# A change to a kernel

A Trainium2 kernel in Tile. Each change is traced through the code before it is run; then its result is given, and at the end why.

## The inputs

From the reference program:

~~~python
D_MODEL = 1024
BATCH = 1
SEQ = 1024
DEPTH = 2
A_WIDTH = 512
A_CONV = 3
B_WIDTH = 512
B_CONV = 31
C_HEADS = 8
C_HEAD_DIM = 64
IDX_HEADS = 8
IDX_DIM = 32
TOPK_MAX = 256
DIFF_HEADS = 4
DIFF_HEAD_DIM = 64
NUM_BUCKETS = 32
MAX_DISTANCE = 128
N_ATTN_HEADS = C_HEADS + DIFF_HEADS
N_GROUPS = 4
EXPERTS_PER_GROUP = 8
N_EXPERTS = N_GROUPS * EXPERTS_PER_GROUP
TOP_E = 2
D_EXPERT = 512
Q_BLOCK = 128
MOE_BLOCK = 128
EPS = 1e-6
N_EVEN = (DEPTH + 1) // 2
N_ODD = DEPTH // 2
AB_SIZES = (A_WIDTH, A_WIDTH, A_WIDTH, B_WIDTH, B_WIDTH)
AB_IN = 3 * A_WIDTH + 2 * B_WIDTH
C_WIDTH = C_HEADS * C_HEAD_DIM
DIFF_QK = DIFF_HEADS * 2 * DIFF_HEAD_DIM
DIFF_V = DIFF_HEADS * 2 * DIFF_HEAD_DIM
CD_SIZES = (C_WIDTH, C_WIDTH, C_WIDTH, IDX_HEADS * IDX_DIM, IDX_DIM, IDX_HEADS, DIFF_QK, DIFF_QK, DIFF_V)
CD_IN = 3 * C_WIDTH + IDX_HEADS * IDX_DIM + IDX_DIM + IDX_HEADS + 2 * DIFF_QK + DIFF_V
kernel_name = 'hybrid_conv_sparse_diff_hmoe_trunk'
~~~

The reference program's inputs, by name, type and shape:

~~~text
x: float32 [1, 1024, 1024]
c: float32 [1, 1024]
positions: int32 [1, 1024]
rel_bias: float32 [32, 12]
norm_g: float32 [2, 2, 1024]
final_norm_g: float32 [1024]
ada_w: float32 [2, 1024, 6144]
ada_b: float32 [2, 6144]
ab_w_in: float32 [1, 1024, 2560]
ab_conv_a: float32 [1, 3, 512]
ab_conv_b: float32 [1, 31, 512]
ab_conv_b_bias: float32 [1, 512]
ab_ln_g: float32 [1, 512]
ab_ln_b: float32 [1, 512]
ab_w_out: float32 [1, 1024, 1024]
cd_w_in: float32 [1, 1024, 3368]
diff_lam: float32 [1, 4, 64]
diff_norm_g: float32 [1, 128]
cd_w_out: float32 [1, 1024, 1024]
moe_wr_g: float32 [2, 1024, 4]
moe_br_g: float32 [2, 4]
moe_wr_e: float32 [2, 1024, 32]
moe_br_e: float32 [2, 32]
moe_w_gate: float32 [2, 32, 1024, 512]
moe_w_up: float32 [2, 32, 1024, 512]
moe_w_down: float32 [2, 32, 512, 1024]
~~~

## The kernel

This version passes the check below. Parts that the changes do not touch are left out, as marked.

~~~python
import math
from contextlib import ExitStack
import numpy as np
import concourse.bass as bass
import concourse.tile as tile
from concourse import mybir
from concourse.bass import ds
F32 = mybir.dt.float32
F32R = mybir.dt.float32r
BF = mybir.dt.bfloat16
I32 = mybir.dt.int32
AF = mybir.ActivationFunctionType
OP = mybir.AluOpType
AX = mybir.AxisListType
PSUM = bass.MemoryType.PSUM
DRAM = bass.MemoryType.DRAM
P = 128
D = 1024
T = 1024
NT = T // P
KT = D // P
# ... lines 22 to 31 left out
def rd(a, off, *dims):
    return bass.AP(tensor=a.tensor, offset=a.offset + off, ap=[list(d) for d in dims])
class Trunk:
    def mark(self, name):
        pass
# ... lines 37 to 42 left out
        self.const = pool("const", 1)
        self.big = pool("big", 18)
        self.t4p = pool("t4p", 13)
        self.sm = pool("sm", 2)
# ... lines 47 to 50 left out
    def w8(self, shape, dt=F32, name="w8"):
        return self.big.tile(shape, dt, name=name, tag="w8")
    def t4(self, shape, dt=F32, name="t4"):
        return self.t4p.tile(shape, dt, name=name, tag="t4")
    def ps(self, shape=(P, 512), dt=F32, name="ps"):
        return self.psp.tile(list(shape), dt, name=name, tag="ps")
# ... lines 57 to 59 left out
        self.xt = [self.w8([P, 2, D], name="x") for _ in range(4)]
    def xi(self, i):
        return self.xt[i // 2][:, i % 2, :]
# ... lines 63 to 66 left out
        self.ident = c.tile([P, P], F32, name="ident")
        nc.vector.tensor_scalar(self.ident, io, 0.0, None, op0=OP.is_equal)
        self.ones = c.tile([P, P], F32, name="ones")
# ... lines 70 to 80 left out
        self.tokf = c.tile([P, NT], F32, name="tokf")
        nc.gpsimd.iota(self.tokf, pattern=[[P, NT]], base=0, channel_multiplier=1,
                       allow_small_or_imprecise_dtypes=True)
# ... lines 84 to 94 left out
    def rstd(self, dst, ss, n, n_el=D):
        nc = self.nc
        v = self.sm.tile([P, NT], F32, name="rv", tag="rv")[:, :n]
        y = self.sm.tile([P, NT], F32, name="ry", tag="ry")[:, :n]
        t = self.sm.tile([P, NT], F32, name="rt", tag="rt")[:, :n]
        nc.vector.tensor_scalar(v, ss, 1.0 / n_el, EPS, op0=OP.mult, op1=OP.add)
        nc.scalar.activation(y, v, AF.Sqrt)
        nc.vector.reciprocal(y, y)
        nc.vector.tensor_tensor(t, y, y, op=OP.mult)
        nc.vector.tensor_tensor(t, t, v, op=OP.mult)
        nc.vector.tensor_scalar(t, t, -0.5, 1.5, op0=OP.mult, op1=OP.add)
        nc.vector.tensor_tensor(dst, y, t, op=OP.mult)
# ... lines 107 to 115 left out
        self.cols = {}
# ... lines 117 to 126 left out
        V = self.nc.vector
# ... lines 128 to 140 left out
    def ada_steps(self, jobs, ahead=2, direct=False):
        nc = self.nc
        steps = [(l, m, h, kh) for l, m in jobs for h in range(2) for kh in range(2)]
        pend, later = {}, {}
        def load(n):
            if n >= len(steps):
                return
            l, m, h, kh = steps[n]
            t = self.w8([P, 4, 512], name="adaw")
            nc.sync.dma_start(t, rd(self.i["ada_w"], l * D * 6 * D + kh * 4 * 6 * D + m * D + h * 512,
                                    (8 * 6 * D, P), (6 * D, 4), (1, 512)))
            pend[n] = t
# ... lines 153 to 196 left out
    def gate_bcast(self, n, lo=0, width=D, part=P, tile_=None, p0=0):
        t = tile_ if tile_ is not None else self.t4([P, width], name="gb")
        self.nc.scalar.dma_start(t[p0:p0 + part], rd(self.gd, n * D + lo, (0, part), (1, width)))
        return t
    def norm_sq(self, x):
        xn = self.t4([P, D], name="xn")
        ss = self.sm.tile([P, 1], F32, name="ss", tag="ss")
        self.nc.scalar.activation(xn, x, AF.Square, accum_out=ss)
        return xn, ss
    def norm_tile(self, i, store=None, sq=None, x=None):
        nc = self.nc
        x = self.xi(i) if x is None else x
        xn, ss = sq or self.norm_sq(x)
        r = self.sm.tile([P, 1], F32, name="rs", tag="rs")
        self.rstd(r, ss, 1)
        nc.scalar.activation(xn.rearrange("p (k j) -> p j k", k=KT), x.rearrange("p (j k) -> p j k", k=KT),
                             AF.Copy, scale=r)
        if store is not None:
            (nc.scalar if i >= 6 else nc.sync).dma_start(store[i * P:(i + 1) * P, :], xn)
        return xn
    def moe_begin(self, l):
        nc = self.nc
        wr = self.t4([P, KT, 36], name="wr")
        nc.scalar.dma_start(wr[:, :, 0:4], rd(self.i["moe_wr_g"], l * D * 4, (32, P), (4, KT), (1, 4)))
        nc.scalar.dma_start(wr[:, :, 4:36], rd(self.i["moe_wr_e"], l * D * 32, (256, P), (32, KT), (1, 32)))
# ... lines 222 to 234 stand in the diff
        nc.scalar.dma_start(slots.rearrange("(p b) c -> p (b c)", p=P), ini)
        rt = self.sm.tile([P, 384], F32, name="rt", tag="sc3", bufs=1)
# ... lines 237 to 239 left out
        val = rt[:, 256:304].rearrange("p (i k c) -> p i k c", k=2, c=3)
        for k in range(2):
            for c in range(2):
# ... lines 243 to 248 stand in the diff
        m["xgs"] = [self.t4([P, D], name="xg") for _ in range(2)]
        for t in m["xgs"]:
            nc.gpsimd.memset(t, 0.0)
        self.G = self.gate_bcast(2 * l + 1)
# ... lines 253 to 259 left out
        m["xn", i] = self.norm_tile(i, m["xs"], m.pop(("sq", i)))
    def moe_tile_pe(self, i):
        nc, m = self.nc, self.mo
        hT = self.t4([P, KT, P], name="hTt")
        xn = m.pop(("xn", i))
# ... lines 265 to 278 left out
            nc.tensor.matmul(pl, lhsT=hT[:, k, :], rhs=m["wr"][:, k, :], start=(k == 0), stop=(k == KT - 1))
# ... lines 280 to 296 left out
        V = nc.vector
# ... lines 298 to 312 left out
        val = m["val"][:, i0:i1]
# ... lines 314 to 332 left out
        V.tensor_tensor(sub, lgg, bc(gm, NG), op=OP.subtract)
# ... lines 334 to 352 left out
        V.tensor_tensor(ohs, roh[0], roh[1], op=OP.add)
# ... lines 354 to 363 left out
        V.tensor_tensor(m2, m2, m1, op=OP.subtract)
# ... lines 365 to 377 left out
        pt = sm(n)
        red(pt, sub, OP.add)
        V.tensor_scalar(m1, m2, 1.0, None, op0=OP.add)
        V.tensor_tensor(pt, pt, m1, op=OP.mult)
# ... lines 382 to 385 left out
        V.scalar_tensor_tensor(di, posk, float(NE), ev, op0=OP.mult, op1=OP.add)
# ... lines 387 to 398 left out
        k, last = 0, sum(tl for _, tl, _ in m["ohs"]) - 1
        for _, tl, o in m["ohs"]:
# ... lines 401 to 404 left out
        for _, tl, o in m["ohs"]:
# ... lines 406 to 411 left out
        V = nc.vector
        m["tab"] = self.t4([P, D], name="tab")
        t = m["tab"][:, 704:708 + 4 * NE]
        br, bcol, kr = t[:, 0:NE], t[:NE, 4 * NE:4 * NE + 1], t[:, NE:2 * NE]
        mx, fc = t[:, 4 * NE + 1:4 * NE + 3], t[:NE, 4 * NE + 3:4 * NE + 4]
        row, col = self.count("first")
        V.scalar_tensor_tensor(kr, row, float(NE), self.iota_m, op0=OP.mult, op1=OP.add)
        V.scalar_tensor_tensor(fc, col, float(NE), self.col_m, op0=OP.mult, op1=OP.add)
# ... lines 420 to 425 left out
        V.tensor_tensor(br, br, self.iota_m, op=OP.add)
        V.tensor_tensor(bcol, bcol, self.col_m, op=OP.add)
# ... lines 428 to 431 left out
        V = nc.vector
        br, bcol, kr, R, kc, mx = m["rf"]
        row, col = self.count("all")
        cc = mx[:NE, 1:2]
        V.scalar_tensor_tensor(kr, row, float(NE), br, op0=OP.mult, op1=OP.add)
        V.scalar_tensor_tensor(kc, col, float(NE), bcol, op0=OP.mult, op1=OP.add)
# ... lines 438 to 452 left out
        V = nc.vector
# ... lines 454 to 456 left out
        pt = self.ps((P, 3, 3 * NE))
# ... lines 458 to 468 left out
        V = self.nc.vector
        ti = tab.bitcast(I32)
        pt = m["pt"].rearrange("p b (e c) -> p b e c", c=3)
# ... lines 472 to 476 left out
        V = nc.vector
# ... lines 478 to 482 left out
        V.tensor_tensor(nb, c, self.capr, op=OP.subtract)
        V.tensor_scalar(ti, nb, 0.0, 127.0, op0=OP.max, op1=OP.add)
        V.tensor_scalar(ti, ti, 7, None, op0=OP.arith_shift_right)
        V.tensor_copy(nb, ti)
        V.tensor_tensor_scan(inc, self.ones[:NE, :NE], nb, 0.0, op0=OP.mult, op1=OP.add)
        V.tensor_tensor(nb, inc, nb, op=OP.subtract)
        V.tensor_scalar(ot, nb, self.col_e, None, op0=OP.is_le)
        V.scalar_tensor_tensor(ot, inc, self.col_e, ot, op0=OP.is_gt, op1=OP.mult)
        V.scalar_tensor_tensor(st, nb, -128.0, self.capr, op0=OP.mult, op1=OP.add)
        V.tensor_tensor(st, st, ot, op=OP.mult)
        V.tensor_tensor(e, e, ot, op=OP.mult)
# ... lines 494 to 505 left out
    def load_expert(self, l, es):
        nc = self.nc
        G, U, W = (self.i[n] for n in ("moe_w_gate", "moe_w_up", "moe_w_down"))
        ws = [{} for _ in es]
# ... lines 510 to 528 left out
        n, ws, xT = b["n"], b["w"], b["xT"]
        if k0 == 0:
            b["ps"] = self.ps2() if n == P else self.ps()
# ... lines 532 to 562 left out
        pt = self.ps((P, 4, n))
# ... lines 564 to 570 left out
        n, ws, hT = b["n"], b["w"], b["hT"]
# ... lines 572 to 729 left out
        self.mo = None
        self.mark("combine")
        return y
    def split(self, raw, hi, lo, heavy=False):
        nc = self.nc
        nc.scalar.activation(hi, raw, AF.Copy)
        (nc.gpsimd if heavy else nc.vector).tensor_tensor(lo, raw, hi.bitcast(F32), op=OP.subtract)
# ... lines 737 to 741 left out
    def load_w(self, src, off, pitch, rows, width):
        t = self.w8([P, rows, width], name="wraw")
        self.nc.sync.dma_start(t, rd(src, off, (rows * pitch, P), (pitch, rows), (1, width)))
        return t
    def split_w(self, t, rows, width):
        hi = self.w8([P, rows, width], F32R, name="whi")
        lo = self.w8([P, rows, width], F32R, name="wlo")
        self.split(t, hi, lo, heavy=True)
        return hi, lo
    def make_hT(self, l, xns, half, hi, lo):
# ... lines 752 to 754 left out
        for k in range(KT):
# ... lines 756 to 758 left out
            pf = pt.rearrange("p q t -> p (q t)")
# ... lines 760 to 765 left out
    def load_x(self):
        self.new_x()
        for i in range(NT):
            (self.nc.sync if i % 2 else self.nc.scalar).dma_start(self.xi(i), rd(self.i["x"], i * P * D, (D, P), (1, D)))
    def conv_mixer(self):
        nc = self.nc
        V, A, PE = nc.vector, nc.scalar, nc.tensor
# ... lines 773 to 823 stand in the diff
        wb = self.c0[:, 384:508].rearrange("p (t b) -> p t b", b=4)
        wa = self.c0[:, 508:520].rearrange("p (t b) -> p t b", b=4)
        cb, lg, lb = (self.c0[:, 520 + 4 * j:524 + 4 * j] for j in range(3))
        vec = self.t4([P, 2, P], name="vec")
        A.dma_start(vec[:124, 0], rd(self.i["ab_conv_b"], 0, (P, 124), (1, P)))
        for r0, n, nm in ((0, 12, "ab_conv_a"), (12, 4, "ab_conv_b_bias"), (16, 4, "ab_ln_g"), (20, 4, "ab_ln_b")):
            A.dma_start(vec[r0:r0 + n, 1], rd(self.i[nm], 0, (P, n), (1, P)))
        pv = self.ps((P, 2, P))
        PE.transpose(pv[:, 0, :124], vec[:124, 0], self.ident[:124, :124])
# ... lines 833 to 850 stand in the diff
            pm, pvr = p2[:, 0], p2[:, 1]
            for b in range(4):
                PE.matmul(pm, lhsT=o512, rhs=u[b][:, hs], start=(b == 0), stop=(b == 3))
            yield 0.0
            yield 0.0
# ... lines 856 to 881 left out
        def drain(t):
            while fill and t > 0:
                d = next(fill[0], None)
                if d is None:
                    fill.pop(0)
                else:
                    t -= d
# ... lines 889 to 898 stand in the diff
                        self.mm3(pp, whi[:, k, bb * P:(bb + 1) * P], wlo[:, k, bb * P:(bb + 1) * P],
                                 hhi[k // 2][:, k % 2, hs], hlo[k // 2][:, k % 2, hs], k == 0, k == KT - 1)
                    next(ada, None)
                    if nm == "glu":
                        if h == 0:
                            v[b] = self.t4([P, T], name="v")
                        A.activation(v[b][:, hs], pp, AF.Sigmoid)
                    elif nm == "val":
# ... lines 907 to 912 stand in the diff
                        if h == 0:
                            m[b] = self.t4([P, T], name="m")
                        A.activation(m[b][:, hs], pp, AF.Copy)
                    elif nm == "xa":
                        V.tensor_tensor(m[b][:, hs], m[b][:, hs], pp, op=OP.mult)
                        if h == 1:
# ... lines 919 to 923 left out
                            m.pop(b)
                    else:
                        V.tensor_tensor(z[b][:, hs], z[b][:, hs], pp, op=OP.mult)
                        if h == 1:
# ... lines 928 to 934 stand in the diff
                    if n == len(order) - 1 and h == 1 and bb == 0:
                        yb = [(self.w8([P, 2, T], F32R, name="yhi"), self.w8([P, 2, T], F32R, name="ylo"))
                              for _ in range(2)]
# ... lines 938 to 949 stand in the diff
    def out_raw(self, W, h, q, r):
        t = self.t4([P, 2, 512], name="wraw")
        self.nc.sync.dma_start(t, rd(W, (q * 512 + r * 256) * D + h * 512, (D, P), (P * D, 2), (1, 512)))
        self.nc.vector.tensor_tensor(t, t, self.Go[:, None, h * 512:(h + 1) * 512].to_broadcast([P, 2, 512]), op=OP.mult)
        return t
# ... lines 955 to 967 stand in the diff
                    self.split(t, hi, lo, heavy=True)
                else:
# ... lines 970 to 976 stand in the diff
                next(self.rt)
                self.route_first()
                self.moe_first()
            if b == 2 and i >= 2:
# ... lines 981 to 985 left out
                if i in (4, 6):
                    for _ in range(4):
                        next(self.rt)
# ... lines 989 to 1002 stand in the diff
                    w = ws[h, b // 2]
                    self.mm3(pp, yhi[b // 2][:, b % 2, ts], ylo[b // 2][:, b % 2, ts],
# ... lines 1005 to 1007 left out
                x = self.xi(i)[:, h * 512:(h + 1) * 512]
# ... lines 1009 to 1017 left out
        for _ in range(2):
# ... lines 1019 to 1023 left out
        for _ in self.rt:
            pass
        for _ in self.route_steps(7, 8):
            pass
    def lam_consts(self):
        nc, V = self.nc, self.nc.vector
# ... lines 1030 to 1035 stand in the diff
            V.tensor_tensor(t[:, 2 * k, :], t[:, 2 * k, :], t[:, 2 * k + 1, :], op=OP.mult)
            V.tensor_reduce(s[:, k:k + 1], t[:, 2 * k, :], axis=AX.X, op=OP.add)
# ... lines 1038 to 1045 stand in the diff
        n = np.arange(0, 4 * 128, dtype=np.int64)
        r = np.log(np.maximum(n, 1).astype(np.float32) / np.float32(16)) / np.float32(math.log(8.0))
# ... lines 1048 to 1050 left out
    def attn_any(self, yhi, ylo, xd):
        nc, tc = self.nc, self.tc
        V, A, PE = nc.vector, nc.scalar, nc.tensor
        W = self.i["cd_w_in"]
# ... lines 1055 to 1059 left out
        for i in range(NT):
            xi = self.t4([P, D], name="axi")
            nc.sync.dma_start(xi, xd[i * P:(i + 1) * P, :])
            xn = self.norm_tile(i, x=xi)
# ... lines 1064 to 1240 left out
    def dnorm(self, t):
        nc = self.nc
        ss = self.sm.tile([P, 1], F32, name="ss", tag="ss")
        nc.scalar.activation(self.junk, t, AF.Square, accum_out=ss)
        r = self.sm.tile([P, 1], F32, name="rs", tag="rs")
        self.rstd(r, ss, 1, n_el=128)
        nc.vector.tensor_scalar(t, t, r, None, op0=OP.mult)
    def near_table(self):
# ... lines 1249 to 1254 stand in the diff
        g = self.t4([12, 512], name="gtab")
        nc.gpsimd.memset(g, -self.NEG)
        th = [0] + self.thresholds() + [256]
        for m in range(32):
            d0, d1 = th[m], min(th[m + 1], 256)
# ... lines 1260 to 1266 stand in the diff
            self.nc.scalar.dma_start(t[:, j, :], rd(self.gt, h * P * 512 + 127, (511, P), (1, 256)))
        return t
    def qk_proj(self, hhi, hlo, jobs, store):
        nc = self.nc
        V, A = nc.vector, nc.scalar
        raws, spl = {}, {}
        def load(n):
            if n < len(jobs):
                t = self.t4([P, KT, P], name="wq")
                nc.sync.dma_start(t, rd(self.i["cd_w_in"], jobs[n][0], (8 * 3368, P), (3368, KT), (1, P)))
                raws[n] = t
        def split(n):
            if n < len(jobs):
                w = self.w8([P, 2, KT, P], F32R, name="wq2")
                self.split(raws.pop(n), w[:, 0], w[:, 1], heavy=True)
                spl[n] = w[:, 0], w[:, 1]
        def evac_hi(kind, key, h, pp, S, L):
            for a in (0, 1):
                A.activation(S[64 * a:64 * a + 64, a, h * 512:(h + 1) * 512], pp[64 * a:64 * a + 64], AF.Copy,
                             scale=-0.125 if kind == "q" else 1.0)
# ... lines 1287 to 1314 left out
        for n, (col, kind, key) in enumerate(jobs):
# ... lines 1316 to 1335 left out
    def idx_proj(self, hhi, hlo, raw):
        nc = self.nc
        V, A, G = nc.vector, nc.scalar, nc.gpsimd
# ... lines 1339 to 1341 left out
        def prep(t, n):
            hi, lo = self.t4([P, KT, n], F32R, name="wih"), self.t4([P, KT, n], F32R, name="wil")
            self.split(t, hi, lo, heavy=True)
            return hi, lo
# ... lines 1346 to 1367 left out
        ws = self.sm.tile([P, NT, 8], F32, name="wsg", tag="wsg", bufs=1)
        A.activation(wa, pw, AF.Abs, scale=256.0 ** -0.5)
# ... lines 1370 to 1385 left out
        cols = (2856, 3112, 1024, 1280)
        raw, wv = {}, {}
        def load(q):
            for r in range(2):
                t = self.t4([P, KT, P], name="wraw")
                nc.sync.dma_start(t, rd(self.i["cd_w_in"], cols[q] + P * r, (8 * 3368, P), (3368, KT), (1, P)))
                raw[q, r] = t
        def prep(q):
            hi, lo = self.w8([P, KT, 256], F32R, name="whi"), self.w8([P, KT, 256], F32R, name="wlo")
            for r in range(2):
                self.split(raw.pop((q, r)), hi[:, :, r * P:(r + 1) * P], lo[:, :, r * P:(r + 1) * P], heavy=True)
            wv[q] = hi, lo
# ... lines 1398 to 1419 left out
    def score_steps(self, QI, KI, wa, ws, sc):
        nc = self.nc
        V, A, G = nc.vector, nc.scalar, nc.gpsimd
# ... lines 1423 to 1447 left out
    def select_steps(self, sc, mC, flag):
        nc = self.nc
        V, A = nc.vector, nc.scalar
# ... lines 1451 to 1453 left out
        sm = lambda name, n=6, dt=F32: self.sm.tile([P, n], dt, name="z" + name, tag="z" + name, bufs=1)
# ... lines 1455 to 1466 left out
        pos, zer, lo, hi, t = sm("pos"), sm("zer"), sm("lo"), sm("hi"), sm("t")
        V.tensor_scalar(pos, cg, 256.0, None, op0=OP.is_ge)
        V.tensor_scalar(zer, c0, 256.0, None, op0=OP.is_ge)
        V.tensor_tensor(zer, zer, pos, op=OP.subtract)
        V.tensor_scalar(hi, hi0, 1.0001, 1.0e-30, op0=OP.mult, op1=OP.add)
        V.tensor_tensor(hi, hi, pos, op=OP.mult)
        V.tensor_scalar(t, pos, -1.0, 1.0, op0=OP.mult, op1=OP.add)
        V.tensor_tensor(lo, lo0, t, op=OP.mult)
# ... lines 1475 to 1485 left out
        cand, nxt, cnt, g = sm("cand"), sm("nxt"), sm("cnt"), sm("g")
# ... lines 1487 to 1514 left out
        V.tensor_tensor(o8, o8, m8, op=OP.mult)
        V.tensor_reduce(t, o8, axis=AX.X, op=OP.add)
        nz = sm("nz")
        V.tensor_scalar(nz, zer, -1.0, 1.0, op0=OP.mult, op1=OP.add)
        V.tensor_tensor(t, t, nz, op=OP.mult)
        V.tensor_tensor(o8, m8, b3(t), op=OP.is_gt)
# ... lines 1521 to 1530 left out
        for i in B:
# ... lines 1532 to 1535 left out
            V.tensor_tensor_scan(w[:, :n], self.ones[:, 0:1].to_broadcast([P, n]), e[:, :n], 0.0, op0=OP.mult, op1=OP.add)
            yield
            V.scalar_tensor_tensor(e[:, :n], w[:, :n], need[:, j:j + 1], e[:, :n], op0=OP.is_le, op1=OP.mult)
            V.scalar_tensor_tensor(w[:, :n], sc[i], t[:, j:j + 1], e[:, :n], op0=OP.is_gt, op1=OP.add,
                                   accum_out=vs[:, j:j + 1])
            nc.gpsimd.tensor_scalar(mC[i], w[:, :n], 0.0, -self.NEG, op0=OP.is_equal, op1=OP.mult)
# ... lines 1542 to 1548 stand in the diff
        units = [("d", h, i) for h in range(4) for i in OI] + [("c", p, i) for p in range(4) for i in OI]
        cur, st = {}, {}
        later = []
        def head(kind, h):
            d = dict(store[kind, h])
# ... lines 1554 to 1560 left out
            d["ss"] = self.sm.tile([P, NT], F32, name="dss", tag="dss")
# ... lines 1562 to 1644 left out
        def finish(kind, h, d):
# ... lines 1646 to 1661 left out
            else:
                V.reciprocal(den, den)
                yield
                for g in range(2):
                    pt = self.ps((P, 4, P))
                    for k in range(4):
                        for m in range(2):
                            PE.matmul(pt[64 * m:64 * m + 64, k, :], lhsT=den[:, 4 * g + k, m:m + 1].to_broadcast([P, 64]),
# ... lines 1670 to 1678 stand in the diff
                if u[0] == "c" and u[1] == 0 and u[2] == OI[0]:
                    for _ in sel:
                        pass
                if u[2] == OI[0]:
                    cur[u[0], u[1]] = head(u[0], u[1])
            if p2 is not None:
# ... lines 1685 to 1691 left out
            if p1 is not None:
                combine(p1)
            if u is not None:
                logits(u, 1)
                expo(u, 1)
                self.qk_flush()
# ... lines 1698 to 1716 stand in the diff
        nc, tc = self.nc, self.tc
        V, A = nc.vector, nc.scalar
        xd = self.dr.tile([T, D], F32, name="xd")
        vd = self.dr.tile([T, D], F32, name="vd")
        yT = self.dr.tile([D, T], F32, name="yTd")
        self.mark("d1 norm")
        hhi = [self.w8([P, 2, T], F32R, name="hhi") for _ in range(4)]
        hlo = [self.w8([P, 2, T], F32R, name="hlo") for _ in range(4)]
# ... lines 1725 to 1732 left out
        ss = self.sm.tile([P, NT], F32, name="nss", tag="fss", bufs=1)
        r = self.sm.tile([P, NT], F32, name="nrs", tag="frs", bufs=1)
        xns = {}
# ... lines 1736 to 1784 left out
        hhi = hlo = None
# ... lines 1786 to 1788 left out
        for i in range(3, 8):
            mC[i] = m1[:, o:o + (i + 1) * P]
            o += (i + 1) * P
        nq = 0
        while next(vp, 1) is None or nq < 9:
            if nq < 9:
                next(gen)
# ... lines 1796 to 1826 stand in the diff
            self.attn_any(yhi, ylo, xd)
        self.mark("d1 out")
# ... lines 1829 to 1835 stand in the diff
        self.cond()
        self.load_x()
# ... lines 1838 to 1844 left out
        ss = self.sm.tile([P, NT], F32, name="fss", tag="fss", bufs=1)
# ... lines 1846 to 1879 left out
~~~

## The check

Each version is built for the chip and then run in the instruction-level simulator with its race detector on. The run must end, and the outputs must be finite and agree with the reference within bounds. A version can fail by a data race, a semaphore race, a deadlock, NaN or inf, wrong values, a read of memory that it has not written, or a refusal by the build. The simulator fills memory that was never written with NaN and refuses most reads of bytes that still belong to an earlier tile. Tile gives a tile its slot at its first write; tiles of one tag take their slots in the order in which the code first writes them, while other ready work may be reordered; a deadlock over slots is found when the kernel is built.

## Change 1, to the kernel above

~~~diff
--- before.py
+++ after.py
@@ -222,13 +222,6 @@
         br = self.const.tile([P, 36], F32, name=f"br{l}")
         nc.scalar.dma_start(br[:, 0:4], rd(self.i["moe_br_g"], l * 4, (0, P), (1, 4)))
         nc.scalar.dma_start(br[:, 4:36], rd(self.i["moe_br_e"], l * 32, (0, P), (1, 32)))
-        pb = self.ps((P, 36))
-        s = self.cols["s", l, 1]
-        for k in range(KT):
-            nc.tensor.matmul(pb, lhsT=s[:, k:k + 1].to_broadcast([P, P]), rhs=wr[:, k, :],
-                             start=(k == 0), stop=(k == KT - 1))
-        nc.vector.tensor_tensor(br, br, pb, op=OP.add)
-        nc.vector.tensor_tensor(wr, wr, self.cols["a", l, 1][:, :, None].to_broadcast([P, KT, 36]), op=OP.mult)
         slots = self.dr.tile([(T + P) * NE, 3], F32, name=f"slots{l}")
         ini = self.t4([P, (T // P + 1) * NE * 3], F32, name="ini")
         nc.gpsimd.memset(ini, float(PAD))
@@ -243,6 +236,16 @@
                 nc.gpsimd.tensor_scalar(val[:, :, k, c], self.tokf, 1.0, float(c * k * T), op0=OP.mult, op1=OP.add)
         self.mo = dict(l=l, rt=rt, after=self.dr.tile([1, 1], F32, name=f"after{l}"), val=val, wr=wr, br=br, slots=slots, xs=self.dr.tile([T, D], F32, name=f"xs{l}"),
                        lg=self.t4([P, NT, 36], name="lg"), scr=self.t4([P, D], name="rscr"), ohs=[], sc=[])
+    def moe_fold(self):
+        nc, m = self.nc, self.mo
+        l, wr, br = m["l"], m["wr"], m["br"]
+        pb = self.ps((P, 36))
+        s = self.cols["s", l, 1]
+        for k in range(KT):
+            nc.tensor.matmul(pb, lhsT=s[:, k:k + 1].to_broadcast([P, P]), rhs=wr[:, k, :],
+                             start=(k == 0), stop=(k == KT - 1))
+        nc.vector.tensor_tensor(br, br, pb, op=OP.add)
+        nc.vector.tensor_tensor(wr, wr, self.cols["a", l, 1][:, :, None].to_broadcast([P, KT, 36]), op=OP.mult)
     def moe_pre(self):
         nc, m = self.nc, self.mo
         l = m["l"]
@@ -773,51 +776,63 @@
         W = self.i["ab_w_in"]
         c = self.const
         self.mark("d0 start")
+        col = dict(gb=0, gc=512, xa=1024, val=1536, glu=2048)
+        raws = {0: self.load_w(W, col["glu"], 2560, 8, 256)}
         first = self.ada_steps([(0, 0), (0, 1)], ahead=8, direct=True)
         next(first)
         xnT = [self.w8([P, 2, T], name="xnT") for _ in range(4)]
-        xns = {}
-        def xt(h, k):
-            pt = self.ps((P, 4, P))
-            for q in range(4):
-                PE.transpose(pt[:, q, :], xns[4 * h + q][:, k * P:(k + 1) * P], self.ident)
-            pf = pt.rearrange("p q t -> p (q t)")
-            o = xnT[k // 2][:, k % 2, h * 512:(h + 1) * 512]
-            if k % 2:
-                A.activation(o, pf, AF.Copy)
-            else:
-                V.tensor_copy(o, pf)
+        xns = [self.t4([P, D], name="xn") for _ in range(NT)]
+        ss = self.sm.tile([P, NT], F32, name="nss", tag="fss", bufs=1)
+        r = self.sm.tile([P, NT], F32, name="nrs", tag="frs", bufs=1)
         for h in range(2):
-            for q in range(4):
-                xns[4 * h + q] = self.norm_tile(4 * h + q)
+            hs = slice(4 * h, 4 * h + 4)
+            for i in range(4 * h, 4 * h + 4):
+                A.activation(xns[i], self.xi(i), AF.Square, accum_out=ss[:, i:i + 1])
+            self.rstd(r[:, hs], ss[:, hs], 4)
+            for i in range(4 * h, 4 * h + 4):
+                o, x_ = xns[i].rearrange("p (k j) -> p j k", k=KT), self.xi(i).rearrange("p (j k) -> p j k", k=KT)
+                if i % 2:
+                    A.activation(o, x_, AF.Copy, scale=r[:, i:i + 1])
+                else:
+                    V.tensor_scalar(o, x_, r[:, i:i + 1], None, op0=OP.mult)
+        for h in range(2):
             for k in range(KT):
-                xt(h, k)
-        self.xt = None
+                pt = self.ps((P, 4, P))
+                for q in range(4):
+                    PE.transpose(pt[:, q, :], xns[4 * h + q][:, k * P:(k + 1) * P], self.ident)
+                pf = pt.rearrange("p q t -> p (q t)")
+                o = xnT[k // 2][:, k % 2, h * 512:(h + 1) * 512]
+                if k % 2:
+                    A.activation(o, pf, AF.Copy)
+                else:
+                    V.tensor_copy(o, pf)
+                if k % 2 and h == 0:
+                    next(first)
+        xns = self.xt = None
+        nxt = self.split_w(raws.pop(0), 8, 256)
         for _ in first:
             pass
         self.mark("d0 hT")
         hhi = [self.w8([P, 2, T], F32R, name="hhi") for _ in range(4)]
         hlo = [self.w8([P, 2, T], F32R, name="hlo") for _ in range(4)]
         a_, s_ = self.cols["a", 0, 0], self.cols["s", 0, 0]
-        for k in range(KT):
-            x_, o = xnT[k // 2][:, k % 2, :], hhi[k // 2][:, k % 2, :]
-            A.activation(o, x_, AF.Identity, bias=s_[:, k:k + 1], scale=a_[:, k:k + 1])
-            V.tensor_scalar(x_, x_, a_[:, k:k + 1], s_[:, k:k + 1], op0=OP.mult, op1=OP.add)
-            V.tensor_tensor(hlo[k // 2][:, k % 2, :], x_, o.bitcast(F32), op=OP.subtract)
-        xnT = None
+        def modulated(h):
+            hs = slice(h * 512, (h + 1) * 512)
+            for k in range(KT):
+                x_, o = xnT[k // 2][:, k % 2, hs], hhi[k // 2][:, k % 2, hs]
+                A.activation(o, x_, AF.Identity, bias=s_[:, k:k + 1], scale=a_[:, k:k + 1])
+                nc.gpsimd.tensor_scalar(x_, x_, a_[:, k:k + 1], s_[:, k:k + 1], op0=OP.mult, op1=OP.add)
+                V.tensor_tensor(hlo[k // 2][:, k % 2, hs], x_, o.bitcast(F32), op=OP.subtract)
+        modulated(0)
         self.mark("d0 proj")
         ada = self.ada_steps([(0, 2), (0, 3), (0, 4), (0, 5)] + [(1, m) for m in range(6)], ahead=2)
-        raws = {}
         order = [(n, p) for p in range(2) for n in ("glu", "val")] + \
                 [(n, p) for p in range(2) for n in ("gc", "xa", "gb")]
-        col = dict(gb=0, gc=512, xa=1024, val=1536, glu=2048)
         def load(n):
             if n < len(order):
                 nm, p = order[n]
                 raws[n] = self.load_w(W, col[nm] + 256 * p, 2560, 8, 256)
-        load(0)
         load(1)
-        nxt = self.split_w(raws.pop(0), 8, 256)
         next(ada)
         o512 = self.c0[:, 256:384]
         V.memset(o512, 1.0 / 512)
@@ -833,18 +848,41 @@
         PE.transpose(pv[:, 1, :24], vec[:24, 1], self.ident[:24, :24])
         V.tensor_copy(self.c0[:, 384:508], pv[:, 0, :124])
         V.tensor_copy(self.c0[:, 508:532], pv[:, 1, :24])
-        self.attn_consts()
         v, u, z, m = {}, {}, {}, {}
-        fill = []
+        fill, fill2 = [], []
+        u2, done2 = {}, set()
+        NV = 21
+        def conv31b(b):
+            i_, o = v[b], self.t4([P, T], name="u2")
+            u2[b] = o
+            for s in range(NV, 31):
+                t = o if s == NV else self.t4([P, T], name="tap")
+                A.activation(t[:, s:], i_[:, :T - s], AF.Copy, scale=wb[:, 30 - s, b:b + 1])
+                if s > NV:
+                    nc.gpsimd.tensor_tensor(o[:, s:], o[:, s:], t[:, s:], op=OP.add)
+                yield 2.5
+            done2.add(b)
+        def drain2(t):
+            while fill2 and t > 0:
+                d = next(fill2[0], None)
+                if d is None:
+                    fill2.pop(0)
+                else:
+                    t -= d
         def conv31(b):
             u[b] = self.t4([P, T], name="u")
             o, i_ = u[b], v[b]
             V.tensor_scalar(o, i_, wb[:, 30, b:b + 1], cb[:, b:b + 1], op0=OP.mult, op1=OP.add)
             yield 0.7
-            for s in range(1, 31):
+            for s in range(1, NV):
                 V.scalar_tensor_tensor(o[:, s:], i_[:, :T - s], wb[:, 30 - s, b:b + 1], o[:, s:],
                                        op0=OP.mult, op1=OP.add)
                 yield 1.2
+        def conv31c(b):
+            while b not in done2:
+                drain2(1.0)
+            V.tensor_tensor(u[b][:, NV:], u[b][:, NV:], u2.pop(b)[:, NV:], op=OP.add)
+            yield 1.1
         def lnorm(h):
             hs = slice(h * 512, (h + 1) * 512)
             p2 = self.ps2()
@@ -889,10 +927,20 @@
         ya, w0 = {}, None
         for n, (nm, p) in enumerate(order):
             whi, wlo = nxt
-            load(n + 2)
-            for bb in range(2):
+            if n:
+                load(n + 2)
+            if n == 1:
+                ac = self.attn_consts()
+            if n in (1, 3):
+                next(ac, None)
+            for j in range(4):
+                bb, h = (j % 2, j // 2) if n == 0 else (j // 2, j % 2)
                 b = 2 * p + bb
-                for h in range(2):
+                if n == 0 and j == 2:
+                    modulated(1)
+                    xnT = None
+                    load(2)
+                if True:
                     hs = slice(h * 512, (h + 1) * 512)
                     pp = self.ps()
                     for k in range(KT):
@@ -907,6 +955,9 @@
                         V.tensor_tensor(v[b][:, hs], v[b][:, hs], pp, op=OP.mult)
                         if h == 1:
                             fill.append(conv31(b))
+                            fill2.append(conv31b(b))
+                            if bb:
+                                fill += [conv31c(b - 1), conv31c(b)]
                             if b == 3:
                                 fill += [lnorm(0), lnorm(1)]
                     elif nm == "gc":
@@ -928,7 +979,8 @@
                             if bb == 0:
                                 ya[p] = (self.w8([P, 2, T], F32R, name="yhi"), self.w8([P, 2, T], F32R, name="ylo"))
                             self.split(z.pop(b), ya[p][0][:, bb, :], ya[p][1][:, bb, :])
-                    drain(5.6)
+                    drain(4.4)
+                    drain2(5.0)
                     if n == len(order) - 1 and h == 0 and bb == 0:
                         drain(1000)
                         self.out_begin(self.i["ab_w_out"], 0)
@@ -938,12 +990,13 @@
                         for b_ in range(4):
                             self.split(u[b_], yb[b_ // 2][0][:, b_ % 2, :], yb[b_ // 2][1][:, b_ % 2, :])
                         u.clear()
-                    if bb == 0 and h == 0 and n + 1 < len(order):
+                    if j == (0 if n else 2) and n + 1 < len(order):
                         nxt = self.split_w(raws.pop(n + 1), 8, 256)
         hhi = hlo = None
         for _ in ada:
             pass
         self.mark("d0 out")
+        self.out_prep()
         self.load_x()
         ys = [ya[0], ya[1], yb[0], yb[1]]
         self.out_proj([y[0] for y in ys], [y[1] for y in ys], self.i["ab_w_out"], 0)
@@ -955,13 +1008,21 @@
     def out_begin(self, W, gate):
         self.Go = self.gate_bcast(gate)
         self.oraw = [self.out_raw(W, 0, q, r) for q in range(2) for r in range(2)]
+    def out_prep(self):
+        ws = self.ows = {}
+        for q in range(2):
+            hi, lo = self.w8([P, 4, 512], F32R, name="whi"), self.w8([P, 4, 512], F32R, name="wlo")
+            for r in range(2):
+                rs = slice(2 * r, 2 * r + 2)
+                self.split(self.oraw.pop(0), hi[:, rs], lo[:, rs], heavy=(r == 1))
+                ws[0, 2 * q + r] = hi[:, rs], lo[:, rs]
     def out_proj(self, yhi, ylo, W, gate):
         nc, V = self.nc, self.nc.vector
-        ws = {}
+        ws = self.ows
         def prep(h, q):
             hi = lo = None
             for r in range(2):
-                t = self.oraw.pop(0) if h == 0 else self.out_raw(W, h, q, r)
+                t = self.out_raw(W, h, q, r)
                 if h and q:
                     hi, lo = self.t4([P, 2, 512], F32R, name="whi4"), self.t4([P, 2, 512], F32R, name="wlo4")
                     ws[h, 2 * q + r] = hi, lo
@@ -970,7 +1031,7 @@
                     if r == 0:
                         hi, lo = self.w8([P, 4, 512], F32R, name="whi"), self.w8([P, 4, 512], F32R, name="wlo")
                     rs = slice(2 * r, 2 * r + 2)
-                    self.split(t, hi[:, rs], lo[:, rs], heavy=(h == 1 or r == 1))
+                    self.split(t, hi[:, rs], lo[:, rs], heavy=True)
                     ws[h, 2 * q + r] = hi[:, rs], lo[:, rs]
         def hook(i, b):
             if b == 1 and i == 7:
@@ -989,14 +1050,14 @@
                 if i in (5, 7):
                     for _ in self.rt:
                         pass
-        prep(0, 0)
-        prep(0, 1)
         for h in range(2):
             for i in range(NT):
                 if h == 0 and i == 1:
                     self.moe_begin(gate // 2)
                 if h == 0 and i in (2, 4):
                     prep(1, i // 2 - 1)
+                if h == 0 and i == 6:
+                    self.moe_fold()
                 pp = self.ps()
                 ts = slice(i * P, (i + 1) * P)
                 for b in range(8):
@@ -1030,6 +1091,9 @@
         self.lam0 = 0.8 - 0.6 * math.exp(-0.3)
         t = self.t4([P, 4, 64], name="dl")
         nc.scalar.dma_start(t, rd(self.i["diff_lam"], 0, (0, P), (64, 4), (1, 64)))
+        self.dng = self.const.tile([P, 1], F32, name="dng")
+        nc.scalar.dma_start(self.dng, rd(self.i["diff_norm_g"], 0, (1, P), (1, 1)))
+        yield
         self.lam = self.const.tile([P, 1], F32, name="lam")
         s = self.sm.tile([P, 2], F32, name="ls2", tag="ls2", bufs=1)
         for k in range(2):
@@ -1038,8 +1102,6 @@
         nc.scalar.activation(s, s, AF.Exp)
         V.tensor_tensor(self.lam, s[:, 0:1], s[:, 1:2], op=OP.subtract)
         V.tensor_scalar(self.lam, self.lam, self.lam0, None, op0=OP.add)
-        self.dng = self.const.tile([P, 1], F32, name="dng")
-        nc.scalar.dma_start(self.dng, rd(self.i["diff_norm_g"], 0, (1, P), (1, 1)))
         V.tensor_scalar(self.dng, self.dng, 1.0 - self.lam0, None, op0=OP.mult)
     @staticmethod
     def thresholds():
@@ -1249,6 +1311,7 @@
         nc = self.nc
         rb = self.sm.tile([12, 32], F32, name="rbT", tag="rbT", bufs=1)
         nc.scalar.dma_start(rb, rd(self.i["rel_bias"], 0, (1, 12), (12, 32)))
+        yield
         last = self.sm.tile([12, 1], F32, name="rbl", tag="rbl", bufs=1)
         nc.vector.tensor_copy(last, rb[:, 31:32])
         nc.vector.tensor_scalar(rb, rb, last, -1.0, op0=OP.subtract, op1=OP.mult)
@@ -1260,7 +1323,7 @@
             if d1 > d0:
                 nc.gpsimd.tensor_copy(g[:, 256 - d1:256 - d0], rb[:, m:m + 1].to_broadcast([12, d1 - d0]))
         self.gt = self.dr.tile([12, P, 512], F32, name="gtd")
-        nc.scalar.dma_start(self.gt, g[:, None, :].to_broadcast([12, P, 512]))
+        nc.gpsimd.dma_start(self.gt, g[:, None, :].to_broadcast([12, P, 512]))
     def near(self, hs):
         t = self.t4([P, 4, 256], name="near")
         for j, h in enumerate(hs):
@@ -1542,7 +1605,7 @@
             yield
         V.tensor_scalar(vs, vs, 256.0, None, op0=OP.not_equal)
         V.tensor_reduce(flag, vs, axis=AX.X, op=OP.add)
-    def attn_fast(self, vd, yT, mC, store, gen, sel):
+    def attn_fast(self, vd, yT, mC, store, gen, sel, flag):
         nc = self.nc
         V, A, PE, G = nc.vector, nc.scalar, nc.tensor, nc.gpsimd
         OI = [7, 0, 6, 1, 5, 2, 4, 3]
@@ -1670,9 +1733,51 @@
                                       rhs=self.ident, start=True, stop=True)
                     og = o[:, g * 512:(g + 1) * 512]
                     V.tensor_tensor(og, og, pt.rearrange("p a b -> p (a b)"), op=OP.mult)
-                nc.sync.dma_start(yT[h * P:(h + 1) * P, :], o)
-        def ahead(g):
-            return next(g, None)
+                if h == 3:
+                    A.activation(ys[0][1][:, 1, :], o, AF.Copy)
+                    V.tensor_tensor(ys[1][1][:, 1, :], o, ys[0][1][:, 1, :].bitcast(F32), op=OP.subtract)
+                else:
+                    nc.sync.dma_start(yT[h * P:(h + 1) * P, :], o)
+        ys = []
+        bi = self.sm.tile([1, 1], I32, name="badi", tag="badi", bufs=1)
+        def collect():
+            for _ in gen:
+                pass
+            pq = self.ps()
+            PE.matmul(pq[:1, :2], lhsT=flag, rhs=self.ones[:, 0:2], start=True, stop=False)
+            PE.matmul(pq[:1, :2], lhsT=self.steps, rhs=self.ones[:, 0:2], start=False, stop=True)
+            V.tensor_scalar(bi, pq[:1, 0:1], 1.0, None, op0=OP.min)
+            ys[:] = [[self.w8([P, 2, T], F32R, name=n) for _ in range(4)] for n in ("yhi", "ylo")]
+            raw = {}
+            def load(b):
+                n = 1 if b == 1 else 2
+                t = self.t4([P, 1, T], name="yraw1") if n == 1 else self.w8([P, 2, T], name="yraw")
+                nc.sync.dma_start(t, rd(yT, b * 2 * P * T, (T, P), (P * T, n), (1, T)))
+                raw[b] = t
+            def sp(b, j):
+                t = raw.pop(b) if j or b == 1 else raw[b]
+                for g in range(2):
+                    gs = slice(g * 512, (g + 1) * 512)
+                    self.split(t[:, j, gs], ys[0][b][:, j, gs], ys[1][b][:, j, gs], heavy=True)
+            load(2)
+            yield
+            load(3)
+            sp(2, 0)
+            yield
+            sp(2, 1)
+            load(0)
+            yield
+            sp(3, 0)
+            yield
+            sp(3, 1)
+            load(1)
+            yield
+            sp(0, 0)
+            yield
+            sp(0, 1)
+            sp(1, 0)
+            yield
+        tail = collect()
         p1 = p2 = None
         for u in units + [None, None, None]:
             if u is not None:
@@ -1698,19 +1803,42 @@
                 next(sel, None)
             if p2 is not None:
                 outp(p2)
+            if u is not None and u[:2] == ("c", 3) and u[2] != OI[0]:
+                next(tail)
             later[:] = [g for g in later if next(g, 1) is None]
             p1, p2 = u, p1
         while later:
             later[:] = [g for g in later if next(g, 1) is None]
+        return ys, bi
     def attn_consts(self):
         nc = self.nc
         V = nc.vector
         self.NEG = -1.0e30
-        self.lam_consts()
-        self.near_table()
+        pp_ = self.sm.tile([P, 2, 8], I32, name="ppos", tag="ppos", bufs=1)
+        V.memset(pp_, 0)
+        nc.scalar.dma_start(pp_[:, 0], rd(self.i["positions"], 0, (8, P), (1, 8)))
+        nc.scalar.dma_start(pp_[:P - 1, 1], rd(self.i["positions"], 1, (8, P - 1), (1, 8)))
+        nc.scalar.dma_start(pp_[P - 1:, 1, :7], rd(self.i["positions"], T - 7, (8, 1), (1, 7)))
+        parts = [self.lam_consts(), self.near_table()]
+        for g in parts:
+            next(g)
+        yield
+        for g in parts:
+            for _ in g:
+                pass
         self.lamn = self.const.tile([P, 1], F32, name="lamn")
         V.tensor_scalar(self.lamn, self.lam, -1.0, None, op0=OP.mult)
         self.junk = self.const.tile([P, P], BF, name="junk")
+        V.tensor_scalar(pp_[:, 0], pp_[:, 0], -1, None, op0=OP.bitwise_xor)
+        V.tensor_tensor(pp_[:, 1], pp_[:, 1], pp_[:, 0], op=OP.add)
+        pf = self.sm.tile([P, 8], F32, name="ppf", tag="ppf", bufs=1)
+        V.tensor_copy(pf, pp_[:, 1])
+        V.tensor_scalar(pf, pf, 0.0, None, op0=OP.not_equal)
+        last = self.const.tile([P, 1], F32, name="lastp")
+        V.tensor_scalar(last, self.tokf[:, 0:1], float(P - 1), None, op0=OP.not_equal)
+        V.tensor_tensor(pf[:, 7:8], pf[:, 7:8], last, op=OP.mult)
+        self.steps = self.const.tile([P, 1], F32, name="steps")
+        V.tensor_reduce(self.steps, pf, axis=AX.X, op=OP.add)
         self.cmask = self.const.tile([P, P], F32, name="cmask")
         V.tensor_scalar(self.cmask, self.io, 0.0, -3.0e38, op0=OP.is_gt, op1=OP.mult)
     def attn_layer(self, y):
@@ -1796,31 +1924,10 @@
                 nq += 1
             next(sel)
         self.mark("d1 attn")
-        self.attn_fast(vd, yT, mC, store, gen, sel)
-        yhi = [self.w8([P, 2, T], F32R, name="yhi") for _ in range(4)]
-        ylo = [self.w8([P, 2, T], F32R, name="ylo") for _ in range(4)]
-        def load_y():
-            for b in range(4):
-                t = self.w8([P, 2, T], name="yraw")
-                nc.sync.dma_start(t, rd(yT, b * 2 * P * T, (T, P), (P * T, 2), (1, T)))
-                self.split(t, yhi[b], ylo[b])
-        self.mark("d1 loady")
-        load_y()
-        pp_ = self.t4([1, 2, T], I32, name="ppos") if False else self.t4([1, T], I32, name="ppos")
-        pn = self.t4([1, T], I32, name="ppn")
-        nc.scalar.dma_start(pp_, self.i["positions"])
-        nc.scalar.dma_start(pn[:, :T - 1], self.i["positions"][:, 1:])
-        V.tensor_scalar(pp_, pp_, -1, None, op0=OP.bitwise_xor)
-        V.tensor_tensor(pn[:, :T - 1], pn[:, :T - 1], pp_[:, :T - 1], op=OP.add)
-        bad = self.sm.tile([1, 2], F32, name="bad", tag="bad", bufs=1)
-        pf = self.t4([1, T], name="ppf")
-        V.tensor_copy(pf[:, :T - 1], pn[:, :T - 1])
-        V.tensor_scalar(pf[:, :T - 1], pf[:, :T - 1], 0.0, 0.0, op0=OP.not_equal, op1=OP.add, accum_out=bad[:, 0:1])
-        pq = self.ps()
-        nc.tensor.matmul(pq[:1, :2], lhsT=flag, rhs=self.ones[:, 0:2], start=True, stop=True)
-        V.tensor_tensor(bad[:, 0:1], bad[:, 0:1], pq[:1, 0:1], op=OP.add)
-        bi = self.sm.tile([1, 1], I32, name="badi", tag="badi", bufs=1)
-        V.tensor_scalar(bi, bad[:, 0:1], 1.0, None, op0=OP.min)
+        (yhi, ylo), bi = self.attn_fast(vd, yT, mC, store, gen, sel, flag)
+        self.out_begin(self.i["cd_w_out"], 2)
+        self.out_prep()
+        self.Go = None
         self.mark("d1 if")
         v = nc.values_load(bi[0:1, 0:1], min_val=0, max_val=1)
         with tc.If(v > 0):
@@ -1829,7 +1936,7 @@
         self.new_x()
         for i in range(NT):
             nc.scalar.dma_start(self.xi(i), xd[i * P:(i + 1) * P, :])
-        self.out_begin(self.i["cd_w_out"], 2)
+        self.Go = self.gate_bcast(2)
         self.out_proj(yhi, ylo, self.i["cd_w_out"], 2)
     def build(self):
         nc = self.nc
~~~

### Trace

**Step 1, the hunks in order.**
- `moe_fold` takes the `pb` matmuls and the `br`/`wr` updates out of `moe_begin` (one `ps` tile).
- `conv_mixer` start: `raws[0]` is loaded early (w8), eight `xns` (t4), batched `ss`/`r` (sm tags fss, frs), four extra `next(first)`, and `modulated(h)` per 512 columns with GpSimd.
- `conv31b`, `conv31c`, `drain2`, `NV = 21`: taps 21 to 30 move to ScalarE plus GpSimd, with tiles `u2` and `tap` (t4).
- Projection loop: one `j` loop, another order for n = 0, `load(2)` deferred, `attn_consts` as a generator.
- `out_prep` puts four w8 tiles in `self.ows`; `out_proj` starts with them; the fold is called at h = 0, i = 6.
- `lam_consts` and `near_table` become generators; the `gtd` store moves to GpSimd.
- `attn_fast`: `collect` builds `bi`, the `ys` tiles and the `yT` loads; pair 3 is written directly.
- `attn_consts` computes the position test; `attn_layer` drops the old one and prepares weights before the If.

**Step 2, moe_fold.** Can a reader meet unfolded `wr` or `br`? `moe_begin` runs at h = 0, i = 1 and the fold at h = 0, i = 6. The router matmul reads `m["wr"]` in `moe_tile_lg`, which needs a normalised full row, so h = 1 columns. Names `l`, `wr`, `br` are all in `self.mo`. The call of `hook` is in left-out lines, but its work needs both halves of x. Operands are unchanged.

**Step 3, batched norm.** For h = 0, Square writes `ss[:, 0:4]` one column each, and `self.rstd(r[:, hs], ss[:, hs], 4)` takes n = 4, its temporaries cut to 4. Columns 4 to 7 follow. Tile i then gets `x * r[:, i]` through the same j,k view as `norm_tile`; odd i on ScalarE, even on VectorE, both SBUF with a [P,1] scalar. Square's scratch is overwritten only after it. The eight `xns` take eight of the 13 t4 slots. Tile tracks all these dependencies.

**Step 4, extra `next(first)`.** The steps are 2·2·2 = 8, and the change takes 1 + 4 = 5 before the final loop. The yields of `ada_steps` are left out; one per step would suffice. The w8 count is x 4, wraw 1, adaw 8, xnT 4 = 17; whi and wlo make 19, but the x tiles have had their last read by then.

**Step 5, stale names.** `o, x_` in the norm loop outlive `self.xt = None`. Would they pin w8 slots? Passing code left `x_` on `xnT[3]` the same way. So views do not appear to hold slots, and `self.ows` surviving `out_proj` is likely harmless.

**Step 6, modulated and n = 0.** `modulated(0)` writes columns 0 to 511 of all eight k. Trips of n = 0: j = 0 gives bb 0, h 0; j = 1 gives bb 1, h 0; j = 2 first runs `modulated(1)`, then bb 0, h 1; j = 3 gives bb 1, h 1. Each matmul reads `hs` already written. `v[b]` is made at h = 0 for both bb. `raws.pop(1)` at j = 2 follows `load(1)`; `raws[2]` is loaded at j = 2 and popped in n = 1. For n ≥ 1, j//2, j%2 is the old order. The in-place GpSimd `tensor_scalar` touches SBUF only and comes after the ScalarE read through the tracked WAR. Both hi and the exact value start from the same `x_`; lo absorbs the rounding of hi.

**Step 7, convolution taps.** VectorE does tap 0 (weight 30) and s = 1 to 20; ScalarE s = 21 to 30 (weights 9 to 0). At s = 21 `t` is `o`, which writes `o[:, 21:]`. At s = 22 `tap[:, 22:]` is written and added to `o[:, 22:]`. At s = 30 it is `[:, 30:]`. `u2[:, :21]` is never written; is it read? `conv31c` adds `u2.pop(b)[:, NV:]`, exactly the written part.

**Step 8, can `while b not in done2` spin for ever?** `conv31b(b)` is appended before `conv31c(b)`, and `drain2(1.0)` advances the head of `fill2` at least once. After ten yields, `done2.add(b)` runs and `next` returns None. `lnorm` comes behind `conv31c(3)`, and `drain(1000)` finishes them. At n = 3 the t4 tiles include v, u, u2, tap, dl and gtab. Later z and m replace them; the exact lines are left out.

**Step 9, attn_consts.** First `next` at n = 1: three position DMAs, then both parts to their yield. Second at n = 3: the rest, to the end. Positions: partition p holds 8p to 8p+7 in row 0 and 8p+1 to 8p+8 in row 1. Partition 127 gets 1017 to 1023 in seven slots, and the eighth is the memset 0, so no byte is unwritten. `b + ~a = b - a - 1` is 0 for consecutive positions. Column 7 of partition 127 would be non-zero; `last` is 0 there because `tokf[:, 0]` is p. The count stays exact and `steps` is 0 for ordinary input. The GpSimd store is a plain SWDGE copy without transpose.

**Step 10, collect.** `flag` is complete because `sel` is drained at ("c", 0, 7), before the c3 units. The two matmuls go start True/stop False, then start False/stop True, into one region; only `pq[:1, 0:1]` is read. `tail` is advanced at the seven c3 units after the first, and the body has seven yields, so no StopIteration.

**Step 11, are `yT` rows stored before they are read?** load(2) and load(3) read rows 512 to 1023, the diff heads, finished long before. load(0) is at trip 3, rows 0 to 255. load(1) is at trip 5, rows 256 to 383, pair 2. Pair 2's last unit reaches `outp` at trip 1, as p2; `later` then advances at the ends of trips 1, 2, 3 and 4. The visible finish has one yield before the store; earlier yields are left out, and up to three would still fit. Rows 384 to 511 come from `if h == 3`, inside the c branch, into `ys[0][1][:, 1, :]`, made at trip 1. sp covers (2,0),(2,1),(3,0),(3,1),(0,0),(0,1),(1,0): with pair 3, all eight.

**Step 12, slots round the If.** Before the If w8 holds ys 8 and ows 4 = 12, which leaves 6 for `attn_any` where 10 were free. Its w8 use is left out, so no total can be formed. After it, x adds 4, making 16, and `prep(1, 0)` adds 2, making 18; that was the total before too. `Go` is reloaded before `out_proj` uses it in `out_raw`.

**Step 13, weighing.** No printed line shows a certain fault. The riskiest new access is `load(1)` of pair 2's rows, closed as far as printed by the four `later` advances before trip 5. The remaining risk is a slot deadlock at build, in `attn_any` or in the t4 tag with `u2` and `tap`. The forecast is a pass.

Verdict before the run: it passes the check (chance of passing: 66 in 100).

### Result

The version passed the check.

## Why change 1 passed

A near version deadlocked:

~~~text
DeadlockException: Deadlock detected!
Tile wlo_460 (needed by I-462, InstTensorTensor from kernel.py::736) is waiting for a slot of tag 'w8' of pool 'big' (bufs=18); all of that tag's slots are held by adaw_449, hhi_372, hhi_373, hhi_374, hhi_375, hlo_376, hlo_377, hlo_378, hlo_379, whi_335, whi_459, wlo_336, wraw_404, wraw_422, xnT_158, xnT_159, xnT_160, xnT_161.
If the tiles on a line above must be live at the same time, raise bufs= for their tag or give some of them another tag.
  line 1939, in kernel: with tile.TileContext(nc) as tc:
~~~

From that version to this one (the hunks that bear on the fault; 13 others are left out):

~~~diff
--- before.py
+++ after.py
@@ -901,7 +928,10 @@
         for n, (nm, p) in enumerate(order):
             whi, wlo = nxt
-            load(n + 2)
-            if n == 5:
-                self.attn_consts()
+            if n:
+                load(n + 2)
+            if n == 1:
+                ac = self.attn_consts()
+            if n in (1, 3):
+                next(ac, None)
             for j in range(4):
                 bb, h = (j % 2, j // 2) if n == 0 else (j // 2, j % 2)
@@ -910,4 +940,5 @@
                     modulated(1)
                     xnT = None
+                    load(2)
                 if True:
                     hs = slice(h * 512, (h + 1) * 512)
@@ -956,5 +991,5 @@
                             self.split(u[b_], yb[b_ // 2][0][:, b_ % 2, :], yb[b_ // 2][1][:, b_ % 2, :])
                         u.clear()
-                    if bb == 0 and h == 0 and n + 1 < len(order):
+                    if j == (0 if n else 2) and n + 1 < len(order):
                         nxt = self.split_w(raws.pop(n + 1), 8, 256)
         hhi = hlo = None
~~~

The easiest place to break is the `w8` pool (`bufs=18`) in projection n = 0, where the `xnT` tiles stay live until `modulated(1)`.

In the near version `load(n + 2)` ran at the top of n = 0, and `if bb == 0 and h == 0` called `split_w` at j = 0. The live tiles were hhi/hlo 8, xnT 4, whi/wlo 2, wraw 2 and adaw 1, which is 17. The new whi made 18, and `wlo_460` needed a nineteenth. The message lists exactly these holders.

Three lines prevent this. `if n:` skips the early load. `load(2)` now stands after `modulated(1)`. `if j == (0 if n else 2)` moves the split behind `modulated(1)` as well. The same tiles without xnT then number 8 + 2 + 2 + 1 + 2 = 15. Before j = 2 the count is 8 + 4 + 2 + 1 plus adaw.

The rule comes from the message: a tile waits while all 18 slots of its tag are held. Why `modulated(1)` could not run first and free xnT is not named. Likely its GpSimd `tensor_scalar` stood behind the blocked GpSimd subtraction of `split(..., heavy=True)`.

On a chip. No chip run of this version is shown, and a pass in the simulator leaves that open.

The trace in hindsight. The forecast was right, but no step made the deciding count. Step 6 placed `load(2)` and the n = 0 order without adding up `w8`, and step 4 counted only the earlier phase.

Step 11 is false in "up to three would still fit", said of earlier yields. Four `later` advances come before trip 5, and one yield is visible, so two earlier yields fit.

Step 5 is false in "`o, x_` in the norm loop outlive": `o` is rebound to an `xnT` view in the transpose loop, and only `x_` stays.

Steps 4, 5, 8, 11 and 12 rested partly on left-out lines. The result settles their doubts for this build: the ada yields, stale names, t4 slots, `yT` order and `attn_any` slots.

To carry over. When a change keeps a source tile group live into the first pass of a pipelined loop, count every tile of that tag at the first prefetch and the first split, and check that the total fits in the tag's slots; where it does not, moving them behind the group's last read, as here, is one cure.
